# Fox attention loop: new placement of the PV batch, the output high/low split and the early output-projection matmuls

A Trainium2 kernel in Tile, reviewed for correctness before it was run.

## The reference

~~~python
import math
import jax, jax.numpy as jnp
from jax import lax
import numpy as np
D_MODEL = 1024
BATCH = 1
SEQ = 512
DEPTH = 2
HEAD_DIM = 64
A_GROUPS = ((128, 1), (512, 4), (2048, 16))
A_HEADS_PER_GROUP = 4
A_HEADS = A_HEADS_PER_GROUP * len(A_GROUPS)
A_WIDTH = A_HEADS * HEAD_DIM
B_HEADS = D_MODEL // HEAD_DIM
B_WIDTH = B_HEADS * HEAD_DIM
N_A = DEPTH // 2
N_B = DEPTH - N_A
D_FF = 2816
CONV_W = 3
ROPE_DIM = HEAD_DIM // 4
ROPE_THETA = 500000.0
BLK = 128
EPS = 1e-6
NEG = -1e30
kernel_name = "yoco_dilated_fox_convffn_trunk"
def rms_norm(x, g):
    x32 = x.astype(jnp.float32)
    y = x32 * lax.rsqrt(jnp.mean(x32 * x32, axis=-1, keepdims=True) + EPS)
    return (y * g.astype(jnp.float32)).astype(x.dtype)
def rope_tables(T):
    pos = jnp.arange(T, dtype=jnp.float32)
    inv = ROPE_THETA ** (-jnp.arange(0, ROPE_DIM, 2, dtype=jnp.float32) / ROPE_DIM)
    ang = pos[:, None] * inv[None, :]
    return jnp.cos(ang), jnp.sin(ang)
def apply_rope(t, cos, sin):
    half = ROPE_DIM // 2
    c = cos[None, :, None, :].astype(t.dtype)
    s = sin[None, :, None, :].astype(t.dtype)
    x1 = t[..., :half]
    x2 = t[..., half:ROPE_DIM]
    return jnp.concatenate([x1 * c - x2 * s, x2 * c + x1 * s, t[..., ROPE_DIM:]], axis=-1)
def banded_attention(q, k, v, n_back):
    N, L, H, D = q.shape
    nb = L // BLK
    qb = q.reshape(N, nb, BLK, H, D)
    kb = k.reshape(N, nb, BLK, H, D)
    vb = v.reshape(N, nb, BLK, H, D)
    def with_prev(t):
        prev = jnp.pad(t[:, :-1], ((0, 0), (1, 0), (0, 0), (0, 0), (0, 0)))
        return jnp.concatenate([prev, t], axis=2)
    kc, vc = with_prev(kb), with_prev(vb)
    s = jnp.einsum('nbqhd,nbkhd->nbhqk', qb, kc).astype(jnp.float32) * (D ** -0.5)
    rel = (jnp.arange(BLK)[:, None] + BLK) - jnp.arange(2 * BLK)[None, :]
    band = (rel >= 0) & (rel <= n_back)
    has_prev = (jnp.arange(nb)[:, None, None] > 0) | (jnp.arange(2 * BLK)[None, None, :] >= BLK)
    mask = band[None] & has_prev
    s = jnp.where(mask[None, :, None], s, NEG)
    m = jnp.max(s, axis=-1, keepdims=True)
    p = jnp.exp(s - m)
    l = jnp.sum(p, axis=-1, keepdims=True)
    o = jnp.einsum('nbhqk,nbkhd->nbqhd', (p / l).astype(v.dtype), vc)
    lse = (m + jnp.log(l))[..., 0]
    return o.reshape(N, L, H, D), lse.transpose(0, 1, 3, 2).reshape(N, L, H)
def dilated_mixer(xn, w_qkv, w_o, cos, sin):
    B, T, _ = xn.shape
    qkv = xn @ w_qkv
    q, k, v = jnp.split(qkv, 3, axis=-1)
    q = apply_rope(q.reshape(B, T, A_HEADS, HEAD_DIM), cos, sin)
    k = apply_rope(k.reshape(B, T, A_HEADS, HEAD_DIM), cos, sin)
    v = v.reshape(B, T, A_HEADS, HEAD_DIM)
    G = A_HEADS_PER_GROUP
    outs, lses = [], []
    for g, (window, r) in enumerate(A_GROUPS):
        L = T // r
        Lp = -(-L // BLK) * BLK
        def gather(t):
            t = t[:, :, g * G:(g + 1) * G].reshape(B, L, r, G, HEAD_DIM)
            t = t.transpose(0, 2, 1, 3, 4).reshape(B * r, L, G, HEAD_DIM)
            return jnp.pad(t, ((0, 0), (0, Lp - L), (0, 0), (0, 0)))
        o, lse = banded_attention(gather(q), gather(k), gather(v), window // r)
        o = o[:, :L].reshape(B, r, L, G, HEAD_DIM).transpose(0, 2, 1, 3, 4).reshape(B, T, G, HEAD_DIM)
        lse = lse[:, :L].reshape(B, r, L, G).transpose(0, 2, 1, 3).reshape(B, T, G)
        outs.append(o)
        lses.append(lse)
    alpha = jax.nn.softmax(jnp.stack(lses, axis=0), axis=0)
    o = jnp.concatenate([outs[g] * alpha[g][..., None].astype(outs[g].dtype)
                         for g in range(len(A_GROUPS))], axis=2)
    return o.reshape(B, T, A_WIDTH) @ w_o
def fox_mixer(xn, w_q, w_o, k, v, c):
    B, T, _ = xn.shape
    q = (xn @ w_q).reshape(B, T, B_HEADS, HEAD_DIM)
    c_t = c.transpose(0, 2, 1)
    scale = HEAD_DIM ** -0.5
    outs = []
    for i in range(T // BLK):
        q0, q1 = i * BLK, (i + 1) * BLK
        s = jnp.einsum('bqhd,bkhd->bhqk', q[:, q0:q1], k[:, :q1]).astype(jnp.float32) * scale
        s = s + (c_t[:, :, q0:q1, None] - c_t[:, :, None, :q1])
        causal = jnp.arange(q0, q1)[:, None] >= jnp.arange(q1)[None, :]
        s = jnp.where(causal, s, NEG)
        p = jax.nn.softmax(s, axis=-1).astype(v.dtype)
        outs.append(jnp.einsum('bhqk,bkhd->bqhd', p, v[:, :q1]))
    o = jnp.concatenate(outs, axis=1)
    return o.reshape(B, T, B_WIDTH) @ w_o
def conv_ffn(xn, w_up, cw, cb, w_down):
    a = xn @ w_up
    T = a.shape[1]
    ap = jnp.pad(a, ((0, 0), (CONV_W - 1, 0), (0, 0)))
    a = sum(ap[:, j:j + T] * cw[j] for j in range(CONV_W)) + cb
    gate, val = jnp.split(a, 2, axis=-1)
    return (jax.nn.gelu(gate, approximate=True) * val) @ w_down
def setup_inputs(seed: int = 0) -> dict:
    key = jax.random.key(seed)
    ks = jax.random.split(key, 14)
    def nrm(k, shape, fan_in):
        return jax.random.normal(k, shape, jnp.float32) * fan_in ** -0.5
    return {
        "x": jax.random.normal(ks[0], (BATCH, SEQ, D_MODEL), jnp.float32),
        "norm_gains": 1.0 + 0.05 * jax.random.normal(ks[1], (DEPTH, 4, D_MODEL), jnp.float32),
        "w_qkv_a": nrm(ks[2], (N_A, D_MODEL, 3 * A_WIDTH), D_MODEL),
        "w_o_a": nrm(ks[3], (N_A, A_WIDTH, D_MODEL), A_WIDTH),
        "w_q_b": nrm(ks[4], (N_B, D_MODEL, B_WIDTH), D_MODEL),
        "w_o_b": nrm(ks[5], (N_B, B_WIDTH, D_MODEL), B_WIDTH),
        "kv_norm": 1.0 + 0.05 * jax.random.normal(ks[6], (D_MODEL,), jnp.float32),
        "w_kvf": nrm(ks[7], (D_MODEL, 2 * B_WIDTH + B_HEADS), D_MODEL),
        "b_f": 3.0 + 0.5 * jax.random.normal(ks[8], (B_HEADS,), jnp.float32),
        "w_up": nrm(ks[9], (DEPTH, D_MODEL, 2 * D_FF), D_MODEL),
        "conv_w": nrm(ks[10], (DEPTH, CONV_W, 2 * D_FF), CONV_W),
        "conv_b": 0.01 * jax.random.normal(ks[11], (DEPTH, 2 * D_FF), jnp.float32),
        "w_down": nrm(ks[12], (DEPTH, D_FF, D_MODEL), D_FF),
    }
def reference(x, norm_gains, w_qkv_a, w_o_a, w_q_b, w_o_b, kv_norm, w_kvf, b_f,
              w_up, conv_w, conv_b, w_down):
    B, T, _ = x.shape
    cos, sin = rope_tables(T)
    h = x
    k_sh = v_sh = c_sh = None
    for l in range(DEPTH):
        g = norm_gains[l]
        if l < N_A:
            mix = dilated_mixer(rms_norm(h, g[0]), w_qkv_a[l], w_o_a[l], cos, sin)
        else:
            if l == N_A:
                kvf = rms_norm(h, kv_norm) @ w_kvf
                k_sh = kvf[..., :B_WIDTH].reshape(B, T, B_HEADS, HEAD_DIM)
                v_sh = kvf[..., B_WIDTH:2 * B_WIDTH].reshape(B, T, B_HEADS, HEAD_DIM)
                log_f = jax.nn.log_sigmoid((kvf[..., 2 * B_WIDTH:] + b_f).astype(jnp.float32))
                c_sh = jnp.cumsum(log_f, axis=1)
            j = l - N_A
            mix = fox_mixer(rms_norm(h, g[0]), w_q_b[j], w_o_b[j], k_sh, v_sh, c_sh)
        h = h + rms_norm(mix, g[1])
        f = conv_ffn(rms_norm(h, g[2]), w_up[l], conv_w[l], conv_b[l], w_down[l])
        h = h + rms_norm(f, g[3])
    return h
_drawn_inputs = setup_inputs
def setup_inputs(seed=0):
    import zlib
    import numpy as np
    out = dict(_drawn_inputs(seed))
    spreads = {}
    factors = {'conv_b': 4.734}
    for name, (base, spread) in spreads.items():
        noise = np.random.default_rng([zlib.crc32(name.encode()), seed]).standard_normal(out[name].shape)
        drawn = base * np.exp(spread * noise) if base else spread * noise
        out[name] = __import__('jax').numpy.asarray(drawn.astype(out[name].dtype))
    for name, factor in factors.items():
        out[name] = (out[name] * factor).astype(out[name].dtype)
    return out
~~~

## The kernel before

This version passed the check below.

Parts that the change does not touch are left out, as marked.

~~~python
from contextlib import ExitStack
from itertools import chain
import concourse.bass as bass
import concourse.tile as tile
from concourse import mybir
from concourse.masks import make_identity
from concourse._compat import with_exitstack
F32 = mybir.dt.float32
F32R = mybir.dt.float32r
BF16 = mybir.dt.bfloat16
AF = mybir.ActivationFunctionType
ALU = mybir.AluOpType
D = 1024
T = 512
NB = 4
KD = D // 128
HD = 64
DFF = 2816
NF = DFF // 128
EPS = 1e-6
NEG = -1e30
BIG = 3.0e38
PAIRS = tuple(range(2, 20, 2))
ND = NF // 2
LAST = 3
class Weights:
# ... lines 27 to 32 left out
    def load(self, n):
        while self.n_dma < min(n, len(self.pieces)):
            raw = self.new_raw(self.n_dma)
            for dst, src in self.pieces[self.n_dma](raw):
# ... lines 37 to 39 left out
    def high(self, minus=False):
        if self.n_split < len(self.pieces):
# ... lines 42 to 44 left out
            if scales is None:
                self.nc.scalar.copy(pair[:, 0], raw)
            else:
                for i, g in enumerate(scales):
                    s = slice(i * 1024 // len(scales), (i + 1) * 1024 // len(scales))
# ... lines 50 to 56 left out
    def low(self):
        if self.half_done:
            raw, pair = self.half_done.pop()
            scales = self.scales.get(self.n_split)
            if scales is None:
                self.nc.vector.tensor_tensor(pair[:, 1], raw, pair[:, 0].bitcast(F32), ALU.subtract)
            else:
                for i, g in enumerate(scales):
                    s = slice(i * 1024 // len(scales), (i + 1) * 1024 // len(scales))
# ... lines 66 to 83 left out
    def split(self, n):
        while self.n_split < min(n, len(self.pieces)):
            self.high()
            self.low()
# ... lines 88 to 92 left out
def trunk_kernel(ctx, tc, x, norm_gains, w_qkv_a, w_o_a, w_q_b, w_o_b, kv_norm, w_kvf, b_f,
# ... lines 94 to 96 left out
    cst = ctx.enter_context(tc.tile_pool(name="cst", bufs=1))
    p8 = ctx.enter_context(tc.tile_pool(name="p8", bufs=16))
    p4 = ctx.enter_context(tc.tile_pool(name="p4", bufs=10))
    p2 = ctx.enter_context(tc.tile_pool(name="p2", bufs=8))
    sml = ctx.enter_context(tc.tile_pool(name="sml", bufs=6))
    psp = ctx.enter_context(tc.tile_pool(name="psp", bufs=8, space=bass.MemoryType.PSUM))
    def t8(shape, dt=F32, name="t8"):
        return p8.tile(shape, dt, tag="t8", name=name)
    def t4(shape, dt=F32, name="t4"):
        return p4.tile(shape, dt, tag="t4", name=name)
    def t2(shape, dt=F32, name="t2"):
        return p2.tile(shape, dt, tag="t2", name=name)
    def bank(shape, name="bank"):
        return psp.tile(shape, F32, tag="ps", name=name)
    def small(n, name):
        return sml.tile([128, n], F32, tag=name, name=name)
# ... lines 113 to 140 left out
    def add_ffn(l):
        for c in range(NF):
            if c in PAIRS:
                blocks = (0, 0), (0, DFF), (1, DFF), (1, 0)
                for q, f in blocks if c > PAIRS[0] else (blocks[0], blocks[3], *blocks[1:3]):
                    add_block(w_up[l], q, f + c * 128)
            elif c - 1 not in PAIRS:
# ... lines 148 to 156 left out
    for hf in range(2):
        for s in range(4):
            add(lambda raw, hf=hf, s=s: [(raw.rearrange("p (k c) -> p k c", k=2),
                                          cols(w_kvf, 2 * s, 2, 1024 + hf * 512, 512))])
            if hf == 1 and s == 0:
                add_cols(w_q_b[0], 0)
        if hf == 0:
# ... lines 164 to 176 left out
    W = Weights(nc, new_raw, lambda: t8([128, 2, 1024], F32R, name="w"), pieces)
    ctx.enter_context(tc.manual_schedule())
    h = cst.tile([128, NB, D], F32, name="h")
# ... lines 180 to 185 left out
    eps_t = cst.tile([128, 1], F32, name="eps_t")
    dve.memset(eps_t, EPS)
    g_row = sml.tile([8, 128], F32, tag="grow", name="g_row", bufs=1)
# ... lines 189 to 204 left out
    act.activation(sml.tile([128, 1], F32, tag="sd", name="warm"), eps_t, AF.Sqrt)
    ident = cst.tile([128, 128], F32, name="ident")
# ... lines 207 to 210 left out
    gcol0 = sml.tile([128, 8], F32, tag="gcol0", name="gcol0", bufs=1)
# ... lines 212 to 220 left out
    mask0 = cst.tile([128, 256], F32, name="mask0")
    mask2 = cst.tile([128, 128], F32, name="mask2")
    pool.memset(mask0, 0.0)
    pool.affine_select(mask0[:, 0:128], mask0[:, 0:128], pattern=[[1, 128]], compare_op=ALU.is_ge,
                       fill=NEG, base=0, channel_multiplier=-1)
    pool.affine_select(mask0[:, 128:256], mask0[:, 128:256], pattern=[[-1, 128]], compare_op=ALU.is_ge,
                       fill=NEG, base=0, channel_multiplier=1)
    same = cst.tile([128, 4], F32, name="same")
    def mm3(o, ah, al, bh, bl, first, last, shared=False):
# ... lines 230 to 251 left out
    class Mix:
# ... lines 253 to 256 left out
        def part(self, b, n, o, s, last):
# ... lines 258 to 264 left out
            elif n == 0:
                dve.tensor_scalar(v, ss[:, 0:1], EPS, None, ALU.add)
            else:
                dve.tensor_tensor(v, v, ss[:, n % 2:n % 2 + 1], ALU.add)
            dve.tensor_tensor(m[:, s], o, self.gain[:, s], ALU.mult)
# ... lines 270 to 304 left out
    ALL, LO, HI = slice(0, 512), slice(0, 256), slice(256, 512)
    class Proj:
# ... lines 307 to 309 left out
        def weight(self, kc):
            while len(self.w) <= kc:
                self.w[len(self.w)] = W.get()
            return self.w[kc]
        def step(self, kc, b, hf):
# ... lines 315 to 319 left out
            mm3(self.banks[b, hf], ah[:, s], al[:, s], w[0][:, H2[hf]], w[1][:, H2[hf]], kc == 0, kc == self.KC - 1)
        def both(self, kc, b):
            if (kc, b) not in self.done:
                self.done.add((kc, b))
                for hf in range(2):
                    self.step(kc, b, hf)
        def finish(self, bd, ahead, hook=None):
            n = self.KC - self.R
            if hook is None:
                for kc in range(n):
                    for b in range(NB):
                        self.both(kc, b)
                    self.w[kc] = None
            else:
                self.weight(n - 1)
                for b in range(NB):
                    if b == 2:
                        hook()
                    for kc in range(n):
                        self.both(kc, b)
            for b in range(NB):
                for hf in range(2):
                    for i in range(self.R):
                        if b == 0 and hf == 0:
                            W.ahead = ahead + self.R - i
                        self.step(n + i, b, hf)
                    bd.half(b, hf, hf, self.banks[b, hf])
            W.ahead = 4
    class Boundary:
# ... lines 349 to 354 left out
        def half(self, i, n, hf, o):
            b = self.order[i]
            self.mix.half(b, n, hf, o)
            if n == 0:
                if i >= 2:
                    self.transpose(self.order[i - 2])
                if i >= 1:
                    self.norm(self.order[i - 1])
            else:
                self.mix.add(b)
        def norm(self, b):
# ... lines 366 to 371 left out
    class SharedBoundary(Boundary):
# ... lines 373 to 376 left out
        def half(self, i, n, hf, o):
            b = self.order[i]
            self.mix.half(b, n, hf, o)
            if (i, n) == (3, 0):
                self.transpose(self.order[1], lambda: self.norm(self.order[2]))
            elif n == 0 and i >= 1:
                self.norm(self.order[i - 1])
            if n == 1:
# ... lines 385 to 418 left out
    class Final:
# ... lines 420 to 425 left out
        def half(self, i, n, hf, o):
            self.mix.half(self.order[i], n, hf, o)
            if n and i != NB - 2:
                self.out(self.order[i])
        def part(self, b, n, o, c0):
# ... lines 431 to 462 left out
    def conv_columns(rows):
# ... lines 464 to 466 left out
        cp = sml.tile([128, 4, 44], F32, tag="conv", name="conv", bufs=1)
# ... lines 468 to 497 left out
    def ffn(l, bd, cp, nxt, gain, ahead):
# ... lines 499 to 506 left out
        class Chunk:
            def __init__(self, c, banks, room=None):
                self.c, self.banks, self.room = c, banks, room
            def tap(self, s):
                if s == 0:
                    self.bb = self.room() if self.room else t4([128, 2, T], name="bb")
                tap(self.bb, self.c, s, self.banks[s])
            def taps(self):
# ... lines 515 to 527 left out
        XA, XB = [], []
# ... lines 529 to 544 left out
        class Pair:
# ... lines 546 to 549 left out
            def add(self, key, a, b, op, out=None):
                f = self.f
                f[key] = out if out is not None else t4([128, 1024], name="wsum")
                dve.tensor_tensor(f[key], f[a], f[b], op)
            def s1(self):
# ... lines 555 to 625 left out
        H = slice(0, 512), slice(512, 1024)
# ... lines 627 to 703 left out
        def down(nxt, ahead):
# ... lines 705 to 742 left out
            for i, b in enumerate(nxt.order):
                if ahead and i < 3:
                    W.split(W.n_split + 1)
                if b >= 2:
# ... lines 747 to 750 left out
                    for bp in range(2):
                        p_1(last[0] - 2 + i, bp)
                    if ahead and i == 1:
                        W.split(W.n_split + 1)
                    continue
                narrow = nxt.narrow and i == NB - 1
                for j in last:
                    p_11(j, b, slice(0, 256) if narrow else slice(0, 512))
                if narrow:
                    nxt.part(b, 0, db[b, 0][:, 0:256], 0)
                else:
                    nxt.half(i, 0, 0, db[b, 0])
                for j in last:
# ... lines 764 to 771 left out
        def half_mm(o, w, x, s, start):
            for k in range(4):
                mm3(o, w[:, 0, k, :], w[:, 1, k, :], x[0][:, k, s], x[1][:, k, s], start and k == 0, k == 3, True)
        def up(w, o, kcs):
            wh, wl = (t.rearrange("p (k c) -> p k c", k=8) for t in w)
# ... lines 777 to 820 left out
        for i, p in enumerate(pairs):
            W.n_get += 4
            n, n2 = (pairs[i + k] if i + k < len(pairs) else None for k in (1, 2))
            a, b = m[0], m[-1]
            p.p_7()
            if prev:
# ... lines 827 to 833 left out
                a.tap(1)
            else:
                p.keep_7()
                done.gelu()
                p.p_6()
                done.product()
                a.tap(0)
            if n and prev:
                n.take("A21", "A22")
                n.s1()
# ... lines 844 to 857 left out
            p.sum_3()
            if n and prev:
                n.s3()
            if prev:
                b.tap(1)
            if n:
                n.high("A22", True)
                n.p_1()
            else:
                W.high_added()
                begun = W.get(), bank([128, T], name="up")
                up(*begun, range(4))
            p.sum_4()
            if n and prev:
                n.high("S3")
            if prev:
# ... lines 874 to 882 left out
            if n:
                n.take("A12")
                n.s4()
                n.keep_1()
            else:
                W.high_added()
                pair_load(0)
# ... lines 890 to 941 left out
    st0 = sml.tile([128, 4, 8], F32, tag="st0", name="st0", bufs=1)
    st = sml.tile([128, 3, 4, 8], F32, tag="st", name="st", bufs=1)
    xT = new_xT("xa")
    xP = new_xT("xp")
    rt = sml.tile([128, 2, 4], F32, tag="rt", name="rt", bufs=1)
# ... lines 947 to 968 left out
    def ax(g, b, kc):
        return xs(xP if g else xT, kc, slice(b * 128, b * 128 + 128))
    qks, qkT, PT, V = {}, {}, {}, {}
    def qk_post(g, b, o):
# ... lines 973 to 993 left out
    P = {}
    def softmax(g, b, hd, s, mask, p):
        keep = st[:, g, b] if g else st0[:, b]
        dve.tensor_tensor_reduce(p, s, mask, -0.125, BIG, ALU.add, ALU.min, keep[:, hd:hd + 1])
        act.activation(p, p, AF.Exp, bias=keep[:, hd:hd + 1], scale=-1.0, accum_out=keep[:, 4 + hd:5 + hd])
    def scores(g, b):
        q = qkT[g]
        k0 = 0 if b else 1
        banks = [bank([128, 2, 256], name="s_ps") for _ in range(2)]
        for pr in range(2):
# ... lines 1004 to 1012 left out
    def score_row(g):
# ... lines 1014 to 1023 left out
        for b in range(4):
            P[g, b, 0] = p = t2([128, 4, 128], name="p")
            for hh in range(2):
                for pr in range(2):
                    softmax(g, b, 2 * pr + hh, banks[b // 2 * 2, hh][:, b % 2, pr, :],
                            mask0[:, 128:256] if g == 1 else mask2, p[:, 2 * hh + pr, :])
    def p_transpose(g, b):
        if b == 0:
            PT[g] = [t8([128, 4, 4, 128], name=f"PT{g}_{i}") for i in range(2 if g == 0 else 1)]
        for pr in range(len(PT[g])):
            p = P.pop((g, b, pr))
            o = bank([128, 4, 128], name="pT_ps")
            js = [0, 1, 2, 3] if (g or b) else [1, 3]
            pf = p.rearrange("p a c -> p (a c)")
            for j in js:
                pe.transpose(o[:, j, :], pf[:, j * 128:(j + 1) * 128], ident)
            if len(js) == 4:
                act.copy(PT[g][pr][:, b], o)
            else:
                for j in js:
                    act.copy(PT[g][pr][:, b, j], o[:, j, :])
# ... lines 1045 to 1050 left out
    def factors():
        m, l = st[:, :, :, 0:4], st[:, :, :, 4:8]
        mn = sml.tile([128, 4, 4], F32, tag="f_mn", name="f_mn", bufs=1)
        f = sml.tile([128, 3, 4, 4], F32, tag="f_f", name="f_f", bufs=1)
        w = sml.tile([128, 3, 4, 4], F32, tag="f_w", name="f_w", bufs=1)
# ... lines 1056 to 1072 left out
    def pv(g, pr):
        o = bank([128, T], name="o_ps")
        for b in range(4):
            for hh in range(2):
# ... lines 1077 to 1079 left out
                if g == 0:
                    ks = [0, 1] if b else [1]
                    for k in ks:
                        pe.matmul(ov, V[g][:, b - 1 + k, vs], PT[g][hh][:, b, 2 * pr + k, :],
                                  start=k == ks[0], stop=k == 1)
                else:
                    pe.matmul(ov, V[g][:, b, vs], PT[g][0][:, b, 2 * hh + pr, :], start=True, stop=True)
        ow[g, pr] = t = t2([128, T], name="ow")
        if g == 0:
            act.copy(t, o)
        else:
            act.copy(t.rearrange("p (l r) -> p r l", r=4), o.rearrange("p (r l) -> p r l", r=4))
    OT = {}
# ... lines 1093 to 1126 left out
    L = later
# ... lines 1128 to 1269 left out
    gcol = sml.tile([128, 16], F32, tag="gcol", name="gcol", bufs=1)
# ... lines 1271 to 1282 left out
    wfp = sml.tile([128, 8, 48], F32R, tag="wfp", name="wfp", bufs=1)
# ... lines 1284 to 1286 left out
    bfc = sml.tile([16, 1], F32, tag="bfc", name="bfc", bufs=1)
# ... lines 1288 to 1347 left out
    def keep_values(hf, b, o):
        if hf not in Vt:
            Vt[hf] = t8([128, 4, 512], name=f"Vt{hf}")
        (act.copy if b % 2 else dve.tensor_copy)(Vt[hf][:, b, :], o)
    down1 = down_sums([(1, j) for j in range(6)], in_two, pool, 1, 0)
    first, second = bd2.order[:2], bd2.order[2:]
    gate = gates()
    banks = {b: bank([128, 512], name="v_ps") for b in bd2.order}
    wv = []
    W.ahead = 1
    for sp_, b in [(sp_, b) for b in bd2.order for sp_ in (0, 2)]:
        if len(wv) < 4:
            wv += [value_weight(), value_weight()]
        for s in (sp_, sp_ + 1):
            values(banks, wv[s], s, (b,))
        if (sp_, b) == (0, first[1]):
            bd2.transpose(second[0], lambda: bd2.norm(second[1]))
        if (sp_, b) == (0, second[0]):
            bd2.transpose(second[1])
            W.ahead = 3
        if b in second:
            W.split(min(W.n_split + 1, W.n_get + W.ahead))
            if sp_ == 2:
                for bb in (first[second.index(b)], b):
                    keep_values(0, bb, banks[bb])
    del wv
    next(down1)
    cks = {}
    def load_ck(j):
        t = t4([128, 2, T], name="ck")
        s = cd[2 * j:2 * j + 2, :]
        sp.dma_start(t, bass.AP(tensor=s.tensor, offset=s.offset, ap=[[0, 128], [T, 2], [1, T]]))
        cks[j] = t
    qT = {}
    qps = {}
    def q_part(j, i):
        if j >= 8:
            return
        if i == 0:
            qps[j] = (bank([128, T], name="q_ps"), [t.rearrange("p (k c) -> p k c", k=8) for t in W.get()])
        o, (wh, wl) = qps[j]
        for kc in (2 * i, 2 * i + 1):
            bh, bl = xs(xTq, kc, ALL)
            mm3(o, wh[:, kc, :], wl[:, kc, :], bh, bl, kc == 0, kc == KD - 1)
    def q_high(j):
        if j >= 8:
            return
        o = qps[j][0]
        qT[j] = t = t8([128, 2, 2, T], F32R, name="qst")
        for hh in range(2):
            own, _ = halves(hh)
            act.copy(t[own, 0, hh], o[own])
    def q_low(j):
        if j >= 8:
            return
        o, t = qps.pop(j)[0], qT[j]
        queue = sp if j else pool
        for c in (slice(0, 256), slice(256, T)) if j == 1 else (ALL,):
            for hh in range(2):
                own, other = halves(hh)
                dve.tensor_tensor(t[other, 0, hh, c], o[own, c], t[own, 0, hh, c].bitcast(F32), ALU.subtract)
            queue.dma_start(t[0:64, 1, :, c].bitcast(F32), t[64:128, 0, :, c].bitcast(F32))
            queue.dma_start(t[64:128, 1, :, c].bitcast(F32), t[0:64, 0, :, c].bitcast(F32))
    cd = tc.dram_tile([16, T], F32, name="cd")
    xTq = [], []
    for c in range(8):
        keys(c)
        for kc in range(2 * c, min(2 * c + 2, KD)):
            if kc % 4 == 0:
                for part, name in zip(xTq, ("xqh", "xql")):
                    part.append(t8([128, 4, T], F32R, name=f"{name}{kc // 4}"))
            bd2.second(xTq, kc)
        if 1 <= c <= 5:
            next(gate)
        if c in (0, 1):
            next(down1)
        if c == 6:
            sp.dma_start(cd, c8)
    cqp = bank([128, 4, 16], name="cq_ps")
    for b in range(4):
        pe.transpose(cqp[:, b, :], c8[:, b * 128:(b + 1) * 128], ident[:16, :16])
    cq = sml.tile([128, 4, 16], F32, tag="cq", name="cq", bufs=1)
    dve.tensor_copy(cq, cqp)
    banks = [bank([128, 512], name="v_ps") for _ in range(4)]
    for s in range(4):
        values(banks, value_weight(), s, range(4))
        next(down1, None)
        if s == 0:
            W.ahead = 2
            q_part(0, 0)
            q_part(0, 1)
            load_ck(0)
        elif s == 1:
            q_part(0, 2)
        elif s == 2:
            q_part(0, 3)
            q_high(0)
            q_low(0)
    for b in range(4):
        keep_values(1, b, banks[b])
    prob = {}
    bia = {}
    def f_bias(j, i):
        n = (i + 1) * 128
        bias = t4([128, 2, T], name="bias")
        for hh in range(2):
            hd = 2 * j + hh
            pool.tensor_scalar(bias[:, hh, :n], cks[j][:, hh, :n], -1.0, cq[:, i, hd:hd + 1], ALU.mult, ALU.add)
        pool.affine_select(bias[:, :, n - 128:n], bias[:, :, n - 128:n], pattern=[[0, 2], [-1, 128]],
                           compare_op=ALU.is_ge, fill=NEG, base=0, channel_multiplier=1)
        bia[j, i] = bias
    def f_scores(j, i):
        n = (i + 1) * 128
        nn = max(n, 256)
        if i < 2:
            o = bank([128, 2, 256], name="s_ps")
            s = [o[:, hh] for hh in range(2)]
        else:
            s = [bank([128, T], name="s_ps") for _ in range(2)]
        for hh in range(2):
            hd = 2 * j + hh
            k = kst[hd // 4][:, hd % 4, :nn]
            for m in range(2):
                pe.matmul(s[hh][:, :nn], qT[j][:, m, hh, i * 128:(i + 1) * 128], k, start=m == 0, stop=m == 1)
        return s
    def f_exp(j, i, s):
        n = (i + 1) * 128
        bias = bia.pop((j, i))
        p = t4([128, 2, T], name="prob")
        nm, ls = small(2, "nm"), small(2, "ls")
        for hh in range(2):
            dve.tensor_tensor_reduce(p[:, hh, :n], s[hh][:, :n], bias[:, hh, :n], -0.125, BIG, ALU.add, ALU.min,
                                     nm[:, hh:hh + 1])
            act.activation(p[:, hh, :n], p[:, hh, :n], AF.Exp, bias=nm[:, hh:hh + 1], scale=-1.0,
                           accum_out=ls[:, hh:hh + 1])
        prob[j, i] = (p, ls)
    def f_norm(j, i):
        n = (i + 1) * 128
        p, ls = prob[j, i]
        rl = small(2, "rl")
        dve.reciprocal(rl, ls)
        for hh in range(2):
            dve.tensor_scalar(p[:, hh, :n], p[:, hh, :n], rl[:, hh:hh + 1], None, ALU.mult)
    pT = {}
    def f_transpose(j, i):
        p, _ = prob.pop((j, i))
        for hh in range(2):
            if i >= 2 or hh == 0:
                o = bank([128, 4, 128], name="pT_ps")
                t = t2([128, 4, 128], name="pT")
            k0 = (i + 1) * hh if i < 2 else 0
            for k in range(i + 1):
                pe.transpose(o[:, k0 + k, :], p[:, hh, k * 128:(k + 1) * 128], ident)
            if i >= 2 or hh == 1:
                act.copy(t[:, :k0 + i + 1], o[:, :k0 + i + 1])
            pT[j, i, hh] = t[:, k0:k0 + i + 1]
    ops = {}
    OTb = {}
    def f_pv(j, i):
        if i == 0:
            ops[j] = bank([128, T], name="o_ps")
        o = ops[j]
        for k in range(i + 1):
            for hh in range(2):
                hd = 2 * j + hh
                pe.matmul(o[64 * hh:64 * hh + 64, i * 128:(i + 1) * 128],
                          Vt[hd // 8][:, k, (hd % 8) * 64:(hd % 8) * 64 + 64], pT[j, i, hh][:, k, :],
                          start=k == 0, stop=k == i)
        del pT[j, i, 0], pT[j, i, 1]
    def f_out_high(j):
        o = ops[j]
        if j % 2 == 0:
            OTb[j // 2] = t8([128, 2, 2, T], F32R, name=f"OTb{j // 2}")
        t = OTb[j // 2]
        act.copy(t[:, 0, j % 2, :], o)
    def f_out_low(j):
        o, t = ops.pop(j), OTb[j // 2]
        dve.tensor_tensor(t[:, 1, j % 2, :], o, t[:, 0, j % 2, :].bitcast(F32), ALU.subtract)
    units = [(j, i) for j in range(8) for i in range(4)]
    po = Proj(8, 4, lambda kc: (OTb[kc // 2][:, 0, kc % 2, :], OTb[kc // 2][:, 1, kc % 2, :]))
    wo = W.n_get + 7
    fill = [(kc, b) for b in range(2) for kc in range(4)]
    W.ahead, W.ahead_dma = 1, 1
    for i in range(3):
        q_part(1, i)
        if i == 0:
            W.split(W.n_get + 1)
    f_bias(0, 0)
    N = len(units)
    pv_next = 0
    down1 = down_sums([(1, 9), (1, 10)], in_one, pool, 2, 0)
    for n in range(N + 3):
        live = n < N
        if live:
            j, i = units[n]
            if i == 0 and j + 1 < 8:
                load_ck(j + 1)
            if (j, i) == (6, 0):
                W.ahead_dma = 2
                W.load(W.n_split + 3)
            s = f_scores(j, i)
        if 1 <= n <= N:
            f_norm(*units[n - 1])
        if live:
            f_exp(j, i, s)
            if n + 1 < N:
                f_bias(*units[n + 1])
            if i == 1:
                q_low(j + 1)
            if i == 2 and 2 <= j < 6:
                W.minus()
                W.low_added()
            if i == 2 and j < 2 or (j, i) == (6, 0) or (j, i) >= (6, 2):
                W.low()
            if i == 3 and j:
                f_out_low(j - 1)
            q_part(j + 1 + (i > 0), (i + 3) % 4)
            if (j, i) in ((7, 1), (7, 2)):
                next(down1)
        if 2 <= n < N + 2:
            f_transpose(*units[n - 2])
        if n == N - 6:
            po.both(*fill[0])
        if n % 4 == 2:
            while pv_next < n - 2:
                ju, iu = units[pv_next]
                pv_next += 1
                f_pv(ju, iu)
                if iu == 3:
                    f_out_high(ju)
        if live and i == 0:
            q_high(j + 1)
        if live and (i == (j < 2) or (j, i) == (5, 3) if j < 6
                     else (j, i) >= (6, 1) and W.n_split < wo + 4):
            W.high()
    for _ in range(2):
        next(down1)
    f_out_low(7)
    W.ahead, W.ahead_dma = 4, 2
    cp = conv_columns(load_conv(1))
    bd = Boundary(load_gain(norm_gains[1, 1], "gain11"), load_gain(norm_gains[1, 2], "gain12"), "xc")
    po.finish(bd, 4)
    ffn(1, bd, cp, Final(None), norm_gains[1, 3], 0)
_INS = ["x", "norm_gains", "w_qkv_a", "w_o_a", "w_q_b", "w_o_b", "kv_norm", "w_kvf", "b_f",
        "w_up", "conv_w", "conv_b", "w_down"]
_OUTS = [((1, 512, 1024), "float32")]
def _rope_table():
    import numpy as np
    inv = np.float32(500000.0) ** (-np.arange(0, 16, 2, dtype=np.float32) / np.float32(16))
    ang = np.arange(T, dtype=np.float32)[:, None] * inv.astype(np.float32)[None, :]
    c, s = np.cos(ang), np.sin(ang)
    t = np.concatenate([c, c, -s, s], axis=1).astype(np.float32)
    n = np.arange(T)
    g1 = n.reshape(128, 4).T.reshape(-1)
    return np.ascontiguousarray(t[np.concatenate([n, g1])].reshape(8, 128, 32).transpose(1, 0, 2))
def kernel(**inputs):
    import numpy as _np
    import concourse.bacc as _bacc
    import concourse.tile as _tile
    from concourse import mybir as _mybir
    from concourse.bass_utils import run_bass_kernel_spmd as _run
    nc = _bacc.Bacc("TRN2", target_bir_lowering=False, num_devices=1)
    arrays, args = {}, []
    vals = [(name, _np.ascontiguousarray(inputs[name])) for name in _INS] + [("rope", _rope_table())]
    for name, a in vals:
        arrays[f"in_{name}_dram"] = a
        args.append(nc.dram_tensor(f"in_{name}_dram", a.shape, _mybir.dt.from_np(a.dtype), kind="ExternalInput").ap())
    for i, (shape, dtype) in enumerate(_OUTS):
        dt = _mybir.dt.from_np(_np.dtype(dtype))
        args.append(nc.dram_tensor(f"out_{i}_dram", shape, dt, kind="ExternalOutput").ap())
    with _tile.TileContext(nc) as tc:
        trunk_kernel(tc, *args)
    r = _run(nc, [arrays], core_ids=[0])
    return r.results[0]["out_0_dram"]
~~~

## The change

The change re-times the software pipeline over the 32 (head pair, query block) units of the second layer's attention. The PV batch of head pairs 0 to 6 runs one trip later and ahead of that trip's transposes, and the low part of its output is taken one trip after that, so PE and DVE wait less on fresh results. The first half of the output projection for blocks 0 and 1 is spread as filler over the last eight trips that still have transposes, instead of only one filler step. The arithmetic stays the same.

~~~diff
--- before.py
+++ after.py
@@ -1547,10 +1547,14 @@
                 W.load(W.n_split + 3)
             s = f_scores(j, i)
         if 1 <= n <= N:
             f_norm(*units[n - 1])
+        if n == N:
+            f_out_low(n // 4 - 2)
         if live:
             f_exp(j, i, s)
+            if i == 0 and j >= 2:
+                f_out_low(j - 2)
             if n + 1 < N:
                 f_bias(*units[n + 1])
             if i == 1:
                 q_low(j + 1)
@@ -1558,24 +1562,22 @@
                 W.minus()
                 W.low_added()
             if i == 2 and j < 2 or (j, i) == (6, 0) or (j, i) >= (6, 2):
                 W.low()
-            if i == 3 and j:
-                f_out_low(j - 1)
             q_part(j + 1 + (i > 0), (i + 3) % 4)
             if (j, i) in ((7, 1), (7, 2)):
                 next(down1)
-        if 2 <= n < N + 2:
-            f_transpose(*units[n - 2])
-        if n == N - 6:
-            po.both(*fill[0])
-        if n % 4 == 2:
-            while pv_next < n - 2:
+        if n % 4 == 3 or n == N + 2:
+            while pv_next < (n - 3 if n < N else N):
                 ju, iu = units[pv_next]
                 pv_next += 1
                 f_pv(ju, iu)
                 if iu == 3:
                     f_out_high(ju)
+        if 2 <= n < N + 2:
+            f_transpose(*units[n - 2])
+        if N - 6 <= n < N + 2:
+            po.both(*fill[n - N + 6])
         if live and i == 0:
             q_high(j + 1)
         if live and (i == (j < 2) or (j, i) == (5, 3) if j < 6
                      else (j, i) >= (6, 1) and W.n_split < wo + 4):
~~~

## The check

The check is the build for the chip, then a run in the instruction-level simulator with its race detector on. The run must end, and the outputs must be finite and agree with the reference within bounds. The ways it can end:

A. it passes
B. a data race: two accesses to the same memory (SBUF, PSUM or DRAM) that nothing orders, a PSUM bank conflict among them
C. a semaphore race: a wait that different increments can meet, or an increment or clear that is not ordered with a wait and can change what the wait sees
D. deadlock or hang: instructions wait on each other for ever, whether the build finds the cycle, the simulator stops, or the run times out
E. NaN or inf turns up in an output or on the way
F. wrong values: finite, but they differ from the reference by more than the check allows
G. a read of memory that was never written or still holds another tile's data, or an access out of bounds
H. the build refuses the kernel: no space, an operand or instruction that the hardware rules do not allow, or a check of the builder such as low-precision accumulation
I. the chip stops the program with an error

## The review, before the run

`units` has 32 entries, so N = 32 and n runs 0..34. `tc.manual_schedule()` is taken to keep each engine in the written order. The main risks are then a tile used before it exists, a step run twice or never, and slot counts.

**PV coverage.**
- The batch runs at n = 7, 11, …, 31 with limit `n - 3` (4, 8, …, 28), and at n = 34 with limit 32. At n = 3 the limit is 0.
- Every unit runs once, in order.
- Unit u is transposed at n = u+2. The last unit of a batch, 4j+3, is transposed at 4j+5 and read at 4j+7. For the final batch, unit 31 is transposed at 33 and read at 34.
- PV now precedes the trip's own transpose, but never needs it.

**Output high and low.**
- `f_out_high(j)` runs at n = 4j+7 for j = 0..6, and at 34 for j = 7.
- `f_out_low(j - 2)` at i == 0 runs at n = 8, 12, …, 28 for pairs 0..5.
- `f_out_low(n // 4 - 2)` at n = 32 gives pair 6, whose high half was written at n = 31.
- Pair 7 follows the loop. Each `ops.pop(j)` finds its key exactly once.

**Filler.**
- `fill[n - N + 6]` for n = 26..33 gives indices 0..7 of an eight-entry list: kc 0..3 for b = 0, then for b = 1.
- It reads `OTb[0]` and `OTb[1]`. Pair 3's low half is issued at n = 20, before n = 26.
- `finish` calls `both` again, but the `done` set skips these steps. `self.w[kc]` is cleared only there, so blocks 2 and 3 still have their weights.

**Weights.**
- wo0 is high at (5,0) and finished at (5,2). wo1 is high at (5,3), low at (6,0). wo2 is high at (6,1), low at (6,2). wo3 is high at (6,2), low at (6,3), n = 27.
- The gets are at n = 26, 27, 28, 29, all after the split.
- `get` is not shown. The explicit `W.split(W.n_get + 1)` after `q_part(1, 0)` suggests that ahead = 1 covers only the fetched piece, so no new split enters the loop. If it did split wo4 at n = 29, about 11 of 16 p8 slots would be in use.

**PSUM, 8 banks.**
- Scores take 1 or 2 banks until `f_exp`; q takes 1, ending at (6,1); o takes 1; pT takes 1 or 2; the projection takes 2 from n = 26 and 4 from n = 30.
- Worst trip, n = 31: 4 projection + 2 scores + 1 o + 1 pT = 8, even without crediting the scores' release, which is already issued.
- n = 32 and 33: 4 + 2, plus o until its low read, which comes first.
- After the loop `f_out_low(7)` frees o before `finish` opens the other four projection banks, so eight fit.
- `conv_columns` lies between with four banks free, one fewer pair than before.

**Accumulation.** The Trainium skill's page "PSUM — Partial Sum Buffer" says a starting matmul clears the written bits of its bank and quadrants. Projection groups own whole banks, so interleaved transposes and scores cannot disturb them. PV groups still close one query block before the next; the two `hh` groups use different quadrants.

**t2, 8 slots.** One pair needs 1+1+2+2 = 6 pT tiles. The peak is 7 at n = 4j+6, as before; PV then retires 6 before the next transpose. The tail holds 6.

**p8, 16 slots.** n = 7: kst 4, Vt 2, OTb 1, xTq 4, qT 2, w 2 = 15, with kst[0]'s last read already issued. n = 15 and n = 23 also give 15. `Vt[0]` lives one trip longer and OTb starts one trip later, so the peak does not grow.

**p4 and small tiles.** prob, bias, ck and `ls` lifetimes are unchanged, since transpose and norm stay on the same trips.

**Races and numerics.** All touched buffers are tiles, so dependencies are tracked. Summation order within each projection bank is still kc 0..7.

**Least trusted place:** the bank count around n = 30..34 and `conv_columns`, with the hidden `W.get` second. Both close with the numbers above.

A 92%, B 1%, C 1%, D 3%, E 0.5%, F 1%, G 0.5%, H 0.5%, I 0.5%

Forecast: A

## The result

The version passed the check. It also gave the right result on a Trainium2 chip.

## An earlier try

An earlier version of this change read memory that it had not written, or went out of bounds:

~~~text
RuntimeError: Attempt to read data for psum tensor o_ps_7956 (id: 296) accessed memory that's potentially conflicting with
  - s_ps_7860 (line 110, id: 288)
~~~

From that version to this one:

~~~diff
--- before.py
+++ after.py
@@ -1561,19 +1561,19 @@
             if i == 2 and 2 <= j < 6:
                 W.minus()
                 W.low_added()
             if i == 2 and j < 2 or (j, i) == (6, 0) or (j, i) >= (6, 2):
                 W.low()
             q_part(j + 1 + (i > 0), (i + 3) % 4)
             if (j, i) in ((7, 1), (7, 2)):
                 next(down1)
         if n % 4 == 3 or n == N + 2:
-            while pv_next < min(n - 3, N):
+            while pv_next < (n - 3 if n < N else N):
                 ju, iu = units[pv_next]
                 pv_next += 1
                 f_pv(ju, iu)
                 if iu == 3:
                     f_out_high(ju)
         if 2 <= n < N + 2:
             f_transpose(*units[n - 2])
         if N - 6 <= n < N + 2:
             po.both(*fill[n - N + 6])
~~~

## Which parts matter

Each of these was run through the same check:

- the change without its part at lines 1551 to 1553 (from `if live:`) of the kernel before: read memory that it had not written, or went out of bounds ("RuntimeError: Attempt to read data for sbuf tensor OTb0_6761 (id: 743) accessed memory that's potentially conflicting with /   - qst_6364 (line 104, id: 683)")

## Why

**The PV batch at the end of the pipeline.** With N = 32, `if n % 4 == 3 or n == N + 2:` fires at n = 3, 7, …, 31 and at n = 34. The limit `n - 3 if n < N else N` is then 0, 4, …, 28 and finally 32. For j = 0 to 6, unit 4j+3 is transposed at n = 4j+5 and read by `f_pv` at n = 4j+7; unit 31 is transposed at n = 33 and read at n = 34. So the batch may stand before the transposes of its own trip.

The earlier try settles the last limit. `min(n - 3, N)` gives 31 at n = 34, so unit 31, which is (7, 3), got no PV and `f_out_high(7)` never ran. Nothing failed in Python. `ops[7]` had been made by unit (7, 0), and `OTb[3]` had been made for pair 6.

After the loop `f_out_low(7)` reads all 512 columns of `o`. Columns 384 to 511 had never been written under that tile, and those bytes still belonged to an `s_ps` tile. That is the reported conflict between `o_ps_7956` and `s_ps_7860`.

**The low halves.** `f_out_low` pops `ops[j]`, so each pair needs exactly one call, after `f_out_high(j)` and before the first projection matmul that reads it.
- Pairs 0 to 5 get it from `f_out_low(j - 2)` at n = 8, 12, …, 28. Each call comes one trip after the high half, which falls at n = 4j+7.
- Pair 6 gets it at n = 32, from `n // 4 - 2` = 6. Pair 7 gets it after the loop.

The run without the part at lines 1551 to 1553 shows that this part replaces the deleted `if i == 3 and j:` call. Without it, `OTb[0]` is allocated but its low half, `[:, 1]`, is never written. The first reader in code order is `po.both(*fill[n - N + 6])` at n = 26. The message names `OTb0_6761` against an old `qst` tile of the same `t8` tag. The label does not settle whether that run also dropped the `n == N` call.

**The filler.** `N - 6 <= n < N + 2` gives indices 0 to 7 of the eight-entry `fill`. It needs kc 0 to 3, which are pairs 0 to 3; pair 3's low half is issued at n = 20. `self.done` makes `finish` skip these steps. In the lines printed, `self.w[kc] = None` stands only in `finish`, so blocks 2 and 3 still find their weights. Each bank still sums kc in the order 0 to 7.

**Slots.**
- PSUM: at n = 31 the count is 4 projection + 2 scores + 1 `o` + 1 `pT` = 8 of 8. At n = 32, where `pT` needs two banks, `f_out_low(6)` is the last reader of pair 6's bank and stands before them. Pair 7's bank loses its last reader in `f_out_low(7)`, before `po.finish` opens four more.
- `t2`: 7 of 8 at n = 4j+6, after which PV retires 6.

Moving `f_out_low(6)` or `f_out_low(7)` later would eat into this bank margin; not run.

**Not settled.** The body of `W.get` and parts of `high` and `low` are left out, so the readiness of the four projection weights by n = 26 to 29 rests on the pass. No run isolates the filler, the PV placement or the bank margin. Nothing shown gives timing.

## On a chip

The version also gave the right result on a Trainium2 chip, so values are not left open for that run; speed is, since no timing is shown. The Trainium skill's page "PSUM — Partial Sum Buffer" says a group that clears another's written bits yields wrong numbers with no error, so such a fault has to be looked for by comparing values with a reference.

## The review in hindsight

The forecast was right. The deciding step was counting the trips to the very end: "at n = 34 with limit 32". That is the number the earlier try got wrong, with 31. The second deciding step was listing which call serves each pair's low half: "pairs 0..5", then pair 6 at n = 32, then pair 7 after the loop. The run with that part left out shows that a missing call there is fatal; by code order the first reader is the first filler, though the message does not name the reading instruction.

The review checked that each key is popped exactly once. It did not say that a skipped unit would raise no Python error, because `ops[7]` and `OTb[3]` exist anyway. Its statement about `W.get` was marked as an inference from `W.split(W.n_get + 1)`, which is fair for a body left out. No real flaw shows in the steps that decided the result.

## What to carry to other kernels

When a software pipeline is shifted by a trip, evaluate every limit at the drain trips with real numbers: one unit short at the last trip was enough to make a later read touch another tile's PSUM bytes. When a call that finishes a buffer moves, list for each index the one trip that now makes it and the first reader. A tile that exists in a dictionary is not thereby written; an accumulator or a split pair can be allocated by one unit and left partly empty by another.
